# A change to a kernel

A Trainium2 kernel in raw Bass for eight cores. Each change is traced through the code before it is run; then its result is given, and at the end why.

## The inputs

From the reference program:

~~~python
D_MODEL = 1024
BATCH = 4
SEQ = 8192
DEPTH = 1
Q_BLOCK = 128
EPS = 1e-6
FOX_WIDTH = D_MODEL // 2
FOX_HEAD_DIM = 64
FOX_HEADS = FOX_WIDTH // FOX_HEAD_DIM
S5_WIDTH = D_MODEL // 2
S5_GROUP = 16
S5_GROUPS = S5_WIDTH // S5_GROUP
S5_STATE = 64
DT_MIN = 1e-3
DT_MAX = 1e-1
PROJ_SIZES = (FOX_WIDTH, FOX_WIDTH, FOX_WIDTH, FOX_HEADS, FOX_WIDTH,
              S5_WIDTH, S5_WIDTH,
              D_MODEL, D_MODEL)
PROJ_WIDTH = sum(PROJ_SIZES)
def setup_inputs(seed: int = 0) -> dict:
    key = jax.random.key(seed)
    ks = jax.random.split(key, 24)
    D, L, G, P, Cg = D_MODEL, DEPTH, S5_GROUPS, S5_STATE, S5_GROUP
    f32 = jnp.float32
    def nrm(k, shape, fan_in, s=1.0):
        return s * jax.random.normal(k, shape, f32) * fan_in ** -0.5
    x = jax.random.normal(ks[0], (BATCH, SEQ, D), f32)
    c = jax.random.normal(ks[1], (BATCH, D), f32)
    w_ada = nrm(ks[2], (L, D, 3 * D), D, 0.3)
    b_ada = 0.02 * jax.random.normal(ks[3], (L, 3 * D), f32)
    g_norm = 1.0 + 0.05 * jax.random.normal(ks[4], (L, D), f32)
    w_in = nrm(ks[5], (L, D, PROJ_WIDTH), D)
    b_f = 3.0 + 0.5 * jax.random.normal(ks[6], (L, FOX_HEADS), f32)
    n_idx = jnp.arange(P, dtype=f32)
    a_re = -0.5 + 0.01 * jax.random.normal(ks[7], (L, G, P), f32)
    a_im = jnp.broadcast_to(math.pi * n_idx, (L, G, P)) + 0.01 * jax.random.normal(ks[8], (L, G, P), f32)
    log_dt = jax.random.uniform(ks[9], (L, G), f32, math.log(DT_MIN), math.log(DT_MAX))
    b_re = nrm(ks[10], (L, G, P, Cg), 2 * Cg)
    b_im = nrm(ks[11], (L, G, P, Cg), 2 * Cg)
    c_re = nrm(ks[12], (L, G, Cg, P), 2 * P)
    c_im = nrm(ks[13], (L, G, Cg, P), 2 * P)
    d_skip = jax.random.normal(ks[14], (L, S5_WIDTH), f32)
    w_glu = nrm(ks[15], (L, S5_WIDTH, S5_WIDTH), S5_WIDTH)
    b_glu = 0.02 * jax.random.normal(ks[16], (L, S5_WIDTH), f32)
    w_up_a = nrm(ks[17], (L, FOX_WIDTH, D), FOX_WIDTH)
    w_up_b = nrm(ks[18], (L, S5_WIDTH, D), S5_WIDTH)
    w_out = nrm(ks[19], (L, D, D), D)
    g_final = 1.0 + 0.05 * jax.random.normal(ks[20], (D,), f32)
    return {"x": x, "c": c, "w_ada": w_ada, "b_ada": b_ada, "g_norm": g_norm,
            "w_in": w_in, "b_f": b_f, "a_re": a_re, "a_im": a_im, "log_dt": log_dt,
            "b_re": b_re, "b_im": b_im, "c_re": c_re, "c_im": c_im, "d_skip": d_skip,
            "w_glu": w_glu, "b_glu": b_glu, "w_up_a": w_up_a, "w_up_b": w_up_b,
            "w_out": w_out, "g_final": g_final}
~~~

## The kernel

This version passes the check below. Parts that the changes do not touch are left out, as marked.

~~~python
import math
import numpy as np
import ml_dtypes
from contextlib import ExitStack
import concourse.bass as bass
import concourse.mybir as mybir
from concourse.bass_utils import run_bass_kernel_spmd
F32 = mybir.dt.float32
BF16 = mybir.dt.bfloat16
I32 = mybir.dt.int32
AF = mybir.ActivationFunctionType
ALU = mybir.AluOpType
D = 1024
EPS = 1e-6
NCORES = 8
PI = math.pi
C_Q, C_K, C_V, C_F, C_ZA, C_U, C_ZB, C_GA, C_GB = 0, 512, 1024, 1536, 1544, 2056, 2568, 3080, 4104
PW = 5128
GELU_C = 0.7978845608028654
MAGIC = 12582912.0
NCH = 8
NS = 16
T = 8192
KR = 70
TPI = 6.283
# ... lines 26 to 28 left out
    def __init__(self, sem):
        self.sem = sem
        self.n = 0
    def inc(self, ins):
        ins.then_inc(self.sem, 1)
        self.n += 1
        return self.n
def build(NB=8):
    nc = bass.Bass("TRN2", target_bir_lowering=False)
    K = Ctx()
    K.nc = nc
    def din(name, shape, dt=F32):
        return nc.dram_tensor(name, list(shape), dt, kind="ExternalInput").ap()
    def dscr(name, shape, dt):
        return nc.dram_tensor(name, list(shape), dt, kind="Internal").ap()
    K.x = din("x", [T, D])
    K.cT = din("cT", [128, 8])
    K.w_ada = din("w_ada", [D, 3 * D])
    K.bada_col = din("bada_col", [128, 24])
    K.bgate_rep = din("bgate_rep", [128, D])
    K.gn_col = din("gn_col", [128, 8])
    K.w_in = din("w_in", [D, PW])
    K.bf_rep = din("bf_rep", [128, 32])
    K.w_glu = din("w_glu", [512, 512])
    K.bglu_col = din("bglu_col", [128, 4])
    K.w_up_a = din("w_up_a", [512, D])
    K.w_up_b = din("w_up_b", [512, D])
    K.w_out = din("w_out", [D, D])
    K.gfin_rep = din("gfin_rep", [128, D])
    K.s5_lam = din("s5_lam", [32, 2, 2, 64])
    K.s5_ldt = din("s5_ldt", [128, 32])
    K.s5_b = din("s5_b", [128, 32, 16])
    K.s5_bs = din("s5_bs", [128, 32, 16])
    K.s5_c = din("s5_c", [512, 2, 2, 64])
    K.s5_d = din("s5_d", [128, 32])
    K.ident_b = din("ident_b", [128, 128], BF16)
    K.ident_f = din("ident_f", [128, 128])
    K.perm_in = din("perm_b", [128, 128], BF16)
    K.tri_in = din("tri_f", [128, 128])
    K.msk_in = din("msk_b", [128, 128], BF16)
    K.tmask = din("tmask", [128, 128])
    K.nvec = din("nvec", [128, 512])
    K.ones_in = din("ones_rows", [3, T], BF16)
    K.first_in = din("first", [128, 2])
    K.out = nc.dram_tensor("out", [T // 2, D], F32, kind="ExternalOutput").ap()
    K.hT_d = dscr("hT_d", [NCH, 128, 8, 512], BF16)
    K.K_d = dscr("K_d", [8, KR, T], BF16)
    K.Q_d = dscr("Q_d", [8, KR, T // 2], BF16)
    K.V_d = dscr("V_d", [8, 128, 64, 65], BF16)
    K.yaT_d = dscr("yaT_d", [NCH, 128, 4, 512], BF16)
    K.U_d = dscr("U_d", [32, 16, 16, 512], BF16)
    K.M_d = dscr("M_d", [32, 128, 10, 128], BF16)
    K.tab_d = dscr("tab_d", [32, 128, 2, 512], BF16)
    K.y_d = dscr("y_d", [8, 512, 512], BF16)
    K.wo_d = dscr("wo_d", [128, 8, D], BF16)
    with ExitStack() as es:
        K.sem = lambda name: es.enter_context(nc.semaphore(name))
        def sb(name, shape, dt=F32, stack=es):
            return stack.enter_context(nc.sbuf_tensor(name, list(shape), dt))
        def ps(name, shape, dt=F32, stack=es):
            return stack.enter_context(nc.psum_tensor(name, list(shape), dt))
        K.sb = sb
        K.ps = ps
        K.cst = sb("cst", [128, 4])
        K.id_b = sb("id_b", [128, 128], BF16)
        K.id_f = sb("id_f", [128, 128])
        K.perm = sb("perm", [128, 128], BF16)
        K.tri = sb("tri", [128, 128])
        K.msk = sb("msk", [128, 128], BF16)
        K.ones_f = sb("ones_f", [128, 128])
        K.first = sb("first_s", [128, 2])
        K.modc = sb("modc", [128, 16])
        K.acol = sb("acol", [128, 8])
        K.phi = sb("phi", [128, 32])
        K.mag16 = sb("mag16", [128, 32])
# ... lines 104 to 119 left out
def setup(K):
    nc = K.nc
    pe, act, dve, pool, sp = nc.tensor, nc.scalar, nc.vector, nc.gpsimd, nc.sync
    NE = 24
    with ExitStack() as st:
        def sb(name, shape, dt=F32):
            return K.sb(name, shape, dt, st)
        def ps(name, shape, dt=F32):
            return K.ps(name, shape, dt, st)
# ... lines 129 to 183 left out
        N_ADA = 12
        NPQ = 40
# ... lines 186 to 294 left out
        def pool_prog():
            for dst, c0, w in ((K.wk, C_K, 512), (K.wu, C_U, 512), (K.wv, C_V, 512), (K.wf, C_F, 8), (K.wq, C_Q, 512)):
                pool.dma_start(out=dst[:], in_=K.w_in[:, c0:c0 + w].rearrange("(kc p) n -> p kc n", p=128)).then_inc(K.s_wp, 16)
            for i in range(NPQ):
                pool.wait_ge(s_u, i + 1)
                dst = P23[:, :, i, :] if i < 23 else Q17[:, :, i - 23, :]
                pool.tensor_tensor(out=dst, in0=u1[i % 2][:], in1=u2[i % 2][:], op=ALU.add).then_inc(s_pq, 1)
            for b in range(8):
                if b >= 2:
                    pool.wait_ge(s_m[b % 2], 16 * (b // 2))
                if b == 0:
                    pool.wait_ge(s_pq, NPQ)
                pool.tensor_copy(out=M4[b % 2][:, :, 6:8, :].rearrange("p g m q -> p g (m q)"),
                                 in_=Q17[:, 4 * b:4 * b + 4, 1:17, :].rearrange("p g a c -> p g (a c)")).then_inc(s_ca, 1)
        def dve_prog():
            v = Chain(s_v)
            def step(ins):
                v.inc(ins)
                dve.wait_ge(s_v, v.n)
            def reduce_angle(t, ti, tf, x, shift):
                step(dve.tensor_scalar(out=t, in0=x, scalar1=1.0 / (2 * PI), scalar2=64.5 + shift / (2 * PI), op0=ALU.mult, op1=ALU.add))
                step(dve.tensor_copy(out=ti, in_=t))
                step(dve.tensor_copy(out=tf, in_=ti))
                step(dve.tensor_tensor(out=t, in0=t, in1=tf, op=ALU.subtract))
                step(dve.tensor_scalar(out=t, in0=t, scalar1=0.0, scalar2=None, op0=ALU.is_lt))
                step(dve.tensor_tensor(out=tf, in0=tf, in1=t, op=ALU.subtract))
                step(dve.tensor_scalar(out=tf, in0=tf, scalar1=-2 * PI, scalar2=128 * PI + shift, op0=ALU.mult, op1=ALU.add))
                step(dve.tensor_tensor(out=t, in0=x, in1=tf, op=ALU.add))
                dve.tensor_scalar(out=t, in0=t, scalar1=3.14159, scalar2=-3.14159, op0=ALU.min, op1=ALU.max).then_inc(s_arg, 1)
# ... lines 324 to 414 left out
            for b in range(8):
                if b >= 2:
                    dve.wait_ge(s_m[b % 2], 16 * (b // 2))
                M = M4[b % 2]
# ... lines 419 to 440 left out
        def sb(name, shape, dt=F32):
            return K.sb(name, shape, dt, st)
# ... lines 443 to 473 left out
        def act_prog():
            for b in range(8):
                if b >= 2:
                    act.wait_ge(s_st[b % 2], 16 * (b // 2))
                act.wait_ge(s_arg, 2 * b + 1)
                act.activation(out=tcs[b % 2][:, :, 1, :], in_=rr[b % 2][:], func=AF.Sin, scale=TPI).then_inc(s_fun, 1)
                act.wait_ge(s_arg, 2 * b + 2)
                act.activation(out=tcs[b % 2][:, :, 0, :], in_=ra[b % 2][:], func=AF.Sin, scale=-2 * PI, bias=K.cst[:, 2:3]).then_inc(s_fun, 1)
        def dve_prog():
            v = Chain(s_v)
            def step(ins):
                v.inc(ins)
                dve.wait_ge(s_v, v.n)
# ... lines 487 to 512 left out
def proj(K):
    nc = K.nc
    pe, act, dve, pool, sp = nc.tensor, nc.scalar, nc.vector, nc.gpsimd, nc.sync
    with ExitStack() as st:
        def sb(name, shape, dt=F32):
            return K.sb(name, shape, dt, st)
        def ps(name, shape, dt=F32):
            return K.ps(name, shape, dt, st)
# ... lines 521 to 533 left out
        PS_ = sb("p_pairs", [128, 8, 32])
        EX = sb("p_before", [128, 8, 32])
        G = sb("p_G", [128, 4, 8, 16])
# ... lines 537 to 539 left out
        R = hn[0][:, 0:3, 0:512].rearrange("p r (q n) -> p r q n", q=4)
        RN = hn[1][:, 0:3, 0:512].rearrange("p r (q n) -> p r q n", q=4)
        ptr = [ps(f"p_ptr{i}", [128, 2, 512], BF16) for i in range(2)]
        PF = [ps(f"p_pf{i}", [128, 512]) for i in range(5)]
# ... lines 544 to 548 left out
        s_c = K.sem("p_const")
# ... lines 550 to 556 left out
        s_pf = K.sem("p_pf")
# ... lines 558 to 574 left out
        def n_act(i):
            return i // 2 + 1
        def n_dve(i):
            return (i + 1) // 2
# ... lines 579 to 598 left out
        def pool_prog():
            for i in range(2):
                mm = pool.memset(Vs[i][:, :, :, 64:65], 1.0)
            mm.then_inc(s_one, 1)
            pool.wait_ge(s_one, 1)
            for s in range(NS):
                h_t = hT[s % 2]
                if s % 2 == 1:
                    pool.wait_ge(s_hTa, 2 * (s + 1))
                    pool.wait_ge(s_hTd, 2 * (s + 1))
                    pool.dma_start(out=K.hT_d[s // 2], in_=h_t[:]).then_inc(s_hst[s % 2], 16)
                i = at[("K", s, 3)]
                pool.wait_ge(s_pfa, n_act(i))
                pool.wait_ge(s_pfd, n_dve(i))
                for half in range(2):
                    pool.dma_start(out=K.K_d.rearrange("(f a) r n -> a r f n", a=2)[half, 0:64, :, s * 512:(s + 1) * 512],
                                   in_=Ks[s % 2][half * 64:half * 64 + 64]).then_inc(s_kst[s % 2], 16)
                i = at[("V", s, 3)]
                pool.wait_ge(s_pfa, n_act(i))
                pool.wait_ge(s_pfd, n_dve(i))
                pool.dma_start(out=K.V_d[:, :, s * 4:s * 4 + 4, :].rearrange("h p t e -> p h t e"), in_=Vs[s % 2][:]).then_inc(s_vst[s % 2], 16)
                if s % 2 == 1:
                    b = s // 2
                    i = at[("Q", s, 3)]
                    pool.wait_ge(s_pfa, n_act(i))
                    pool.wait_ge(s_pfd, n_dve(i))
                    for half in range(2):
                        pool.dma_start(out=K.Q_d.rearrange("(f a) r n -> a r f n", a=2)[half, 0:64, :, b * 512:(b + 1) * 512],
                                       in_=Qs[b % 2][half * 64:half * 64 + 64]).then_inc(s_qst[b % 2], 16)
            for i in range(2):
                pool.wait_ge(s_kst[i], 32 * 8)
                pool.wait_ge(s_vst[i], 16 * 8)
                pool.wait_ge(s_qst[i], 32 * 4)
            pool.wait_ge(s_hst[1], 16 * 8)
# ... lines 633 to 695 left out
            def copy(dst, src, scale):
                return act.activation(out=dst, in_=src, func=AF.Copy, scale=scale)
            def norm(s):
                x_t = xt[s % 2]
                act.wait_ge(s_x[s % 2], 16 * (s // 2 + 1))
                for t in range(4):
                    if s + t >= 1:
                        act.wait_ge(s_sq, 5 * s + t)
                    act.activation(out=junk[:], in_=x_t[:, t, :], func=AF.Square, accum_out=ss[s % 2][:, t:t + 1]).then_inc(s_sq, 1)
                act.wait_ge(s_sq, 5 * s + 4)
                if s >= 2:
                    act.wait_ge(s_hn, s - 1)
                act.activation(out=rstd[s % 2][:], in_=ss[s % 2][:], func=AF.Sqrt, scale=1.0 / D, bias=K.cst[:, 0:1]).then_inc(s_sq, 1)
# ... lines 709 to 767 left out
        def dve_prog():
            v = Chain(s_v)
            def step(ins):
                v.inc(ins)
                dve.wait_ge(s_v, v.n)
            def copy(dst, src, scale):
                if isinstance(scale, float) and scale == 1.0:
                    return dve.tensor_copy(out=dst, in_=src)
                return dve.tensor_scalar(out=dst, in0=src, scalar1=scale, scalar2=None, op0=ALU.mult)
            def norm(s):
                dve.wait_ge(s_sq, 5 * s + 5)
                dve.reciprocal(out=rstd[s % 2][:], in_=rstd[s % 2][:]).then_inc(s_rs, 1)
                dve.wait_ge(s_rs, s + 1)
                if s >= 2:
                    dve.wait_ge(s_tr, 4 * (s - 1))
                for t in range(4):
                    mm = dve.tensor_scalar(out=hn[s % 2][:, t, :], in0=xt[s % 2][:, t, :], scalar1=rstd[s % 2][:, t:t + 1], scalar2=None, op0=ALU.mult)
                mm.then_inc(s_hn, 1)
            def turned(s, k):
                n = 4 * s + k
                dve.wait_ge(s_tr, n + 1)
                if k == 1 and s >= 2:
                    i = at[("V", s - 2, 3)] + (4 if s % 2 else 0)
                    dve.wait_ge(s_pf, i + 1)
                    dve.wait_ge(s_f, s - 1)
                    if s % 2 == 1:
# ... lines 794 to 799 left out
            def block(s):
                o, ch = s % 2, s // 2
                for j, key in enumerate(uses[at[("K", s, 0)]:at[("V", s, 3)] + 1 + (4 if o else 0)]):
# ... lines 803 to 805 left out
                    if i % 2 == 1:
                        dve.wait_ge(s_pf, i + 1)
                        if kind == "K":
                            if s >= 2:
# ... lines 810 to 831 left out
            step(dve.memset(EX[:, :, 0:1], 0.0))
            dve.wait_ge(s_c, 16)
            norm(0)
            norm(1)
# ... lines 836 to 847 left out
            def by_pair(tile, q, o):
                return tile[:, q].rearrange("p h (c o t) -> p h c o t", c=2, o=2)[:, :, :, o, :]
            def pairs(tile, q):
                return tile[:, :, q * 8:(q + 1) * 8].rearrange("p h (c t) -> p h c t", c=2)
# ... lines 852 to 881 left out
def attn_tiles():
    tiles = []
    for g in range(NCH):
        for h in range(8):
            for kt in range(8 * g):
                tiles.append((g, h, [(kt, 0, 4, 0, False)]))
            P, O = 8 * g, 8 * g + 4
# ... lines 889 to 894 left out
DVE_OPS = {"h": 2, "T": 1, "t1": 1, "t2": 1, "x": 4, "arg": 4, "yo": 1, "nat": 4, "za": 2, "zb": 3, "ua": 1, "ub": 2, "o": 1, "fin": 5}
def plan():
    W = Ctx()
    tiles = attn_tiles()
    W.tiles = tiles
    W.NSLOT = len(tiles) // 2
    W.first = [next(i for i, t in enumerate(tiles) if t[0] * 8 + t[1] == u) for u in range(64)]
    W.last = [W.first[u + 1] - 1 if u + 1 < 64 else len(tiles) - 1 for u in range(64)]
# ... lines 903 to 925 left out
    due = {}
    W.units, W.bank, W.start, W.end = [], {}, {}, {}
    W.before = {}
    W.mm_at = []
    slot, credit = 4, 0.0
    on_bank = [None] * 8
    n_mm = []
    pending = list(order)
    def rate(s):
        return (0.22 if s < 250 else 0.24) if s <= W.NSLOT else 0.95
    n = 0
    while pending or turned:
        if turned and (slot >= turned[0][0] or not pending):
            keys = turned.pop(0)
            slot = max(slot, keys[0])
            pending = keys[1] + pending
        key = pending.pop(0)
        kind = key[0]
        late = slot > W.NSLOT + 1
        bank = n % 2 if not late else min(range(8), key=lambda i: (due[on_bank[i]] if on_bank[i] else -1, i))
# ... lines 946 to 972 left out
        W.end[key] = e
        W.units.append(key)
        W.bank[key] = bank
# ... lines 976 to 1015 left out
    W.n_mm = n_mm
    dve = [e for _, e in sorted(enumerate(dve), key=lambda t: (t[1][0], t[1][1], t[0]))]
    act = [e for _, e in sorted(enumerate(act), key=lambda t: (t[1][0], t[1][1], t[0]))]
    W.end_slot = max(dve[-1][0], act[-1][0], len(n_mm)) + 1
    W.dve_at = [[k for s, _, k in dve if s == a] for a in range(W.end_slot + 1)]
    W.act_at = [[k for s, _, k in act if s == a] for a in range(W.end_slot + 1)]
    W.d1, W.dn, W.an = {}, {}, {}
    c = 0
    for _, _, key in dve:
        W.d1[key] = c + 1
        c += DVE_OPS[key[0]]
        W.dn[key] = c
    for i, (_, _, key) in enumerate(act):
        W.an[key] = i + 1
    W.pf = {key: i + 1 for i, key in enumerate(W.units)}
    return W
def stage2(K):
    nc = K.nc
    pe, act, dve, pool, sp = nc.tensor, nc.scalar, nc.vector, nc.gpsimd, nc.sync
    W = plan()
    tiles, NSLOT, first, last = W.tiles, W.NSLOT, W.first, W.last
    NKV = 4
    with ExitStack() as st:
        def sb(name, shape, dt=F32):
            return K.sb(name, shape, dt, st)
        def ps(name, shape, dt=F32):
            return K.ps(name, shape, dt, st)
        Kc = [sb(f"a_K{i}", [KR, 1024], BF16) for i in range(NKV)]
        Vc = [sb(f"a_V{i}", [128, 8, 65], BF16) for i in range(NKV)]
        Qb = [sb(f"a_Q{i}", [KR, 512], BF16) for i in range(3)]
        pT = [sb(f"a_pT{i}", [128, 1024], BF16) for i in range(3)]
        rec = [sb(f"a_rec{i}", [128, 4]) for i in range(2)]
# ... lines 1048 to 1053 left out
        wua = sb("z_wua", [128, 4, 1024], BF16)
        wub = sb("z_wub", [128, 4, 1024], BF16)
        wgl = sb("z_wgl", [128, 4, 512], BF16)
        wo = sb("z_wo", [128, 8, 1024], BF16)
        hTb = [sb(f"z_hT{i}", [128, 8, 512], BF16) for i in range(2)]
# ... lines 1059 to 1064 left out
        thb = [sb(f"z_th{i}", [128, 512], BF16) for i in range(4)]
        tmp = [sb(f"z_t{i}", [128, 512]) for i in range(4)]
        xj = [sb(f"z_x{i}", [128, D]) for i in range(4)]
        junk = sb("z_junk", [128, D], BF16)
        gfin = sb("z_gfin", [128, D])
        bgl = sb("z_bgl", [128, 4])
        ss2 = [sb(f"z_ss{i}", [128, 4]) for i in range(2)]
        rstd = [sb(f"z_rstd{i}", [128, 4]) for i in range(2)]
        yo = [sb(f"q_y{i}", [128, 512], BF16) for i in range(2)]
        h1 = hTb[1][:].rearrange("p k n -> p (k n)")
        U = [h1[:, i * 1024:(i + 1) * 1024].rearrange("p (d n) -> p d n", d=2) for i in range(2)]
        tb = [h1[:, 2048 + i * 1024:2048 + (i + 1) * 1024].rearrange("p (c n) -> p c n", c=2) for i in range(2)]
        m1 = merged[:].rearrange("p k n -> p (k n)")
        M = [m1[:, i * 1280:(i + 1) * 1280].rearrange("p (m q) -> p m q", m=10) for i in range(2)]
        X = [m1[:, 2560 + i * 512:2560 + (i + 1) * 512].rearrange("p (w n) -> p w n", w=2) for i in range(2)]
        t1, t2 = xj[0][:, 0:512], xj[0][:, 512:1024]
        Z, th5 = xj[1][:, 0:512], xj[1][:, 512:1024]
        xs = [xj[2][:, 0:512], xj[3][:, 0:512]]
        x2 = [xj[2][:, 512:1024], xj[3][:, 512:1024]]
        S = [ps(f"a_S{i}", [128, 1024]) for i in range(2)]
        O = [ps(f"a_O{i}", [128, 512]) for i in range(2)]
        PD = [ps(f"z_pf{i}", [128, 512]) for i in range(2)]
        banks = [PD[0][:], PD[1][:], S[0][:, 0:512], S[0][:, 512:1024], S[1][:, 0:512], S[1][:, 512:1024], O[0][:], O[1][:]]
        s_kv = [K.sem(f"a_kv{i}") for i in range(NKV)]
        s_q = [K.sem(f"a_q{i}") for i in range(3)]
        s_qk = K.sem("a_qk")
        s_exp = K.sem("a_exp")
        s_pv = K.sem("a_pv")
        s_yst = K.sem("a_yst")
        s_pf = K.sem("z_pe")
        s_act = K.sem("z_act")
        s_dve = K.sem("z_dve")
        s_M = [K.sem(f"q_M{i}") for i in range(2)]
        s_y5 = [K.sem(f"q_st{i}") for i in range(2)]
        s_wz = K.sem("z_wz")
        s_wg = K.sem("z_wg")
        s_wu = K.sem("z_wu")
        s_wo = K.sem("z_wo")
        s_c = K.sem("z_const")
        s_bgl = K.sem("z_bgl")
        s_h = [K.sem(f"z_h{i}") for i in range(2)]
        s_ya = K.sem("z_ya")
        s_yb = K.sem("z_yb")
        s_x = [K.sem(f"z_x{i}") for i in range(4)]
        s_out = [K.sem(f"z_out{i}") for i in range(4)]
        pf, an, d1, dn = W.pf, W.an, W.d1, W.dn
        chunks = [(g, h, c) for g in range(NCH) for h in range(8) for c in range(g + 1)]
        chunk_at = {key: i for i, key in enumerate(chunks)}
        chunk_last = [first[g * 8 + h] + 8 * c + 7 if c < g else last[g * 8 + h] for g, h, c in chunks]
        def sp_prog():
            for i, (g, h, c) in enumerate(chunks):
# ... lines 1116 to 1124 left out
                if h == 5 and c == g and g >= 1:
                    sp.wait_ge(s_dve, dn["T", g - 1, 1])
                    sp.dma_start(out=K.yaT_d[g - 1], in_=yaS[:]).then_inc(s_yst, 16)
            sp.wait_ge(s_dve, dn["T", NCH - 1, 1])
            sp.dma_start(out=K.yaT_d[NCH - 1], in_=yaS[:]).then_inc(s_yst, 16)
            for i in range(4):
                sp.wait_ge(s_out[i], 16 * NCH)
        def pool_prog():
            def s5_in(g):
                if g >= 2:
                    pool.wait_ge(s_pf, pf["Y", g - 2])
                    pool.wait_ge(s_dve, dn["x", g - 2])
                pool.dma_start(out=M[g % 2], in_=K.M_d[g]).then_inc(s_M[g % 2], 16)
                pool.dma_start(out=U[g % 2], in_=K.U_d[g].rearrange("(d i) c n -> (i c) d n", d=2)).then_inc(s_M[g % 2], 16)
                pool.dma_start(out=tb[g % 2], in_=K.tab_d[g]).then_inc(s_M[g % 2], 16)
            def weight(dst, src, sem):
                pool.dma_start(out=dst[:], in_=src.rearrange("(kc p) n -> p kc n", p=128)).then_inc(sem, 16)
            def x_in(b, t):
                r0 = (2 * b + 1) * 512 + t * 128
                pool.dma_start(out=xj[t][:], in_=K.x[r0:r0 + 128, :]).then_inc(s_x[t], 16)
            def yb_in(b):
                for fc in range(4):
                    pool.dma_start(out=ybP[:, fc], in_=K.y_d[:, fc * 128:(fc + 1) * 128, b * 64:(b + 1) * 64].rearrange("j p n -> p j n")
                                   ).then_inc(s_yb, 16)
            s5_in(0)
            s5_in(1)
            pool.dma_start(out=bgl[:], in_=K.bglu_col).then_inc(s_c, 16)
            pool.dma_start(out=gfin[:], in_=K.gfin_rep).then_inc(s_c, 16)
            for g in range(2, 34):
                if g < 32:
                    s5_in(g)
                if g == 4:
                    pool.dma_start(out=hTb[0][:], in_=K.hT_d[0]).then_inc(s_h[0], 16)
                    weight(wza, K.w_in[:, C_ZA:C_ZA + 512], s_wz)
                    weight(wzb, K.w_in[:, C_ZB:C_ZB + 512], s_wz)
                    weight(wgl, K.w_glu, s_wz)
                if g == 8:
                    weight(wga, K.w_in[:, C_GA:C_GA + 1024], s_wg)
                    weight(wgb, K.w_in[:, C_GB:C_GB + 1024], s_wg)
                if g == 12:
                    weight(wua, K.w_up_a, s_wu)
                    weight(wub, K.w_up_b, s_wu)
                    pool.dma_start(out=wo[:], in_=K.wo_d).then_inc(s_wo, 16)
                pool.wait_ge(s_dve, dn["yo", g - 2])
                pool.dma_start(out=K.y_d[:, (g - 2) * 16:(g - 1) * 16, :], in_=yo[g % 2][:]).then_inc(s_y5[g % 2], 16)
            for i in range(2):
                pool.wait_ge(s_y5[i], 16 * 16)
            yb_in(0)
            pool.wait_ge(s_yst, 16)
            pool.dma_start(out=yaT[:], in_=K.yaT_d[0]).then_inc(s_ya, 16)
            for t in range(4):
                x_in(0, t)
            for b in range(NCH):
                if b >= 1:
                    for t in range(4):
                        pool.wait_ge(s_dve, dn["fin", b - 1] - 3 + t)
                        n = 4 * (b - 1) + t
                        pool.dma_start(out=K.out[n * 128:(n + 1) * 128, :], in_=xj[t][:]).then_inc(s_out[t], 16)
                if b + 1 < NCH:
                    if b >= 1:
                        pool.wait_ge(s_pf, pf["gb", b - 1, 7])
                    pool.dma_start(out=hTb[(b + 1) % 2][:], in_=K.hT_d[b + 1]).then_inc(s_h[(b + 1) % 2], 16)
                    pool.wait_ge(s_dve, dn["nat", b])
                    yb_in(b + 1)
                    pool.wait_ge(s_dve, dn["za", b, 3])
                    pool.wait_ge(s_yst, 16 * (b + 2))
                    pool.dma_start(out=yaT[:], in_=K.yaT_d[b + 1]).then_inc(s_ya, 16)
# ... lines 1192 to 1196 left out
            for t in range(4):
                pool.wait_ge(s_dve, dn["fin", b] - 3 + t)
                n = 4 * b + t
                pool.dma_start(out=K.out[n * 128:(n + 1) * 128, :], in_=xj[t][:]).then_inc(s_out[t], 16)
        def pe_prog():
# ... lines 1202 to 1225 left out
            def outputs(a):
                pe.wait_ge(s_exp, a + 1)
                for half in range(2):
# ... lines 1229 to 1234 left out
                    if new and u >= 2:
                        pe.wait_ge(s_dve, dn["h", (u - 2) // 8, (u - 2) % 8])
                    o3 = O[u % 2][:, 0:260].rearrange("p (t e) -> p t e", t=4)
                    for j, (kt, i0, nq, off, _) in enumerate(pieces):
# ... lines 1239 to 1243 left out
                    mm.then_inc(s_pv, 1)
            def bank(key):
                if key in W.before:
                    old = W.before[key]
                    if old[0] in ("glu", "ga", "gb"):
                        pe.wait_ge(s_act, an[old])
                    else:
                        old_step = {"S": ("t1",) + old[1:], "W": ("t2",) + old[1:], "Y": ("arg",) + old[1:]}.get(old[0], old)
                        pe.wait_ge(s_dve, d1[old_step])
                elif W.bank[key] >= 2:
                    pe.wait_ge(s_exp, NSLOT)
                    pe.wait_ge(s_dve, dn["h", 7, 7])
                return banks[W.bank[key]]
            def dense():
                for key in W.units:
                    kind = key[0]
                    p = bank(key)
                    if kind in ("S", "W"):
                        g = key[1]
                        w = 0 if kind == "S" else 1
                        pe.wait_ge(s_M[g % 2], 48 * (g // 2 + 1))
                        for d in range(2):
                            u_n = U[g % 2][:, d, :].rearrange("p (o t n) -> p t o n", o=2, n=8)
                            mm = pe.matmul(p, lhsT=M[g % 2][:, 2 * w + d, :], rhs=u_n, start=(d == 0), stop=(d == 1))
                            if d == 1:
                                mm.then_inc(s_pf, 1)
                            yield
                    elif kind == "Y":
                        g = key[1]
                        M_, U_, X_ = M[g % 2], U[g % 2], X[g % 2]
                        pe.matmul(p[:, 0:256], lhsT=M_[:, 4, :], rhs=U_[:, 0, 256:512], start=True, stop=False)
                        yield
                        pe.matmul(p[:, 256:512], lhsT=M_[:, 5, :], rhs=U_[:, 0, 256:512], start=False, stop=False)
                        yield
                        pe.matmul(p[:, 256:512], lhsT=M_[:, 4, :], rhs=U_[:, 1, 256:512], start=False, stop=False)
                        yield
                        pe.wait_ge(s_dve, dn["x", g])
                        for e in range(2):
                            pe.matmul(p[:, e * 256:(e + 1) * 256], lhsT=M_[:, 6 + e, :], rhs=X_[:, 0, :], start=False, stop=False)
                            yield
                            mm = pe.matmul(p[:, e * 256:(e + 1) * 256], lhsT=M_[:, 8 + e, :], rhs=X_[:, 1, :], start=False, stop=(e == 1))
                            if e == 1:
                                mm.then_inc(s_pf, 1)
                            yield
                    elif kind == "T":
                        _, g, w = key
                        pe.wait_ge(s_dve, dn["h", g, 7])
                        pb = p.bitcast(BF16)
                        for i in range(8):
# ... lines 1293 to 1295 left out
                            if i == 7:
                                mm.then_inc(s_pf, 1)
                            yield
                    elif kind == "o":
                        _, b, t, fh = key
                        if t == 0 and fh == 0:
                            pe.wait_ge(s_dve, dn["ub", b, 7])
                            if b == 0:
                                pe.wait_ge(s_wo, 16)
                        for kc in range(8):
                            mm = pe.matmul(p, lhsT=merged[:, kc, t * 128:(t + 1) * 128], rhs=wo[:, kc, fh * 512:(fh + 1) * 512],
                                           start=(kc == 0), stop=(kc == 7))
                            if kc == 7:
                                mm.then_inc(s_pf, 1)
                            yield
                    elif kind in ("glu", "ua", "ub"):
                        _, b, fc = key
                        if kind == "glu" and fc == 0:
                            pe.wait_ge(s_dve, dn["nat", b])
                        if kind == "ua" and fc == 0:
                            pe.wait_ge(s_dve, dn["zb", b, 3])
                            if b == 0:
                                pe.wait_ge(s_wu, 32)
                        wt, y = {"glu": (wgl, ybN), "ua": (wua, yag), "ub": (wub, ybg)}[kind]
                        for kc in range(4):
                            mm = pe.matmul(p, lhsT=wt[:, kc, fc * 128:(fc + 1) * 128], rhs=y[:, kc, :], start=(kc == 0), stop=(kc == 3))
                            if kc == 3:
                                mm.then_inc(s_pf, 1)
                            yield
                    else:
# ... lines 1326 to 1333 left out
                        for kc in range(8):
                            mm = pe.matmul(p, lhsT=wt[:, kc, fc * 128:(fc + 1) * 128], rhs=hTb[b % 2][:, kc, :], start=(kc == 0), stop=(kc == 7))
                            if kc == 7:
                                mm.then_inc(s_pf, 1)
                            yield
            work = dense()
# ... lines 1340 to 1349 left out
        def act_prog():
            def step(key):
                kind = key[0]
                if kind == "s5":
                    g = key[1]
                    act.wait_ge(s_dve, dn["arg", g])
                    if g >= 1:
                        act.wait_ge(s_dve, dn["yo", g - 1])
                    return act.activation(out=th5, in_=x2[g % 2], func=AF.Tanh, scale=GELU_C)
                if kind == "sq":
                    _, b, t = key
                    act.wait_ge(s_dve, dn["o", b, t, 1])
                    if ("sq", b - (t == 0), (t + 3) % 4) in an:
                        act.wait_ge(s_act, an["sq", b - (t == 0), (t + 3) % 4])
                    return act.activation(out=junk[:], in_=xj[t][:], func=AF.Square, accum_out=ss2[b % 2][:, t:t + 1])
                if kind == "rt":
                    b = key[1]
                    act.wait_ge(s_act, an["sq", b, 3])
                    if b >= 2:
                        act.wait_ge(s_dve, dn["fin", b - 2])
                    return act.activation(out=rstd[b % 2][:], in_=ss2[b % 2][:], func=AF.Sqrt, scale=1.0 / D, bias=K.cst[:, 0:1])
                _, b, fc = key
                act.wait_ge(s_pf, pf[key])
                p = banks[W.bank[key]]
                if kind == "za":
                    if fc >= 2:
                        act.wait_ge(s_dve, d1["za", b, fc - 2])
                    elif b >= 1:
                        act.wait_ge(s_dve, dn["ub", b - 1, 7])
                    return act.activation(out=thb[fc % 2][:], in_=p, func=AF.Tanh, scale=0.5)
                if kind == "zb":
                    act.wait_ge(s_dve, d1[("zb", b, fc - 2) if fc >= 2 else ("za", b, fc + 2)])
                    return act.activation(out=thb[fc % 2][:], in_=p, func=AF.Tanh, scale=0.5)
                if kind == "glu":
                    if fc >= 2:
                        act.wait_ge(s_dve, dn["zb", b, fc - 2])
                    elif b >= 1:
                        act.wait_ge(s_dve, dn["ub", b - 1, 7])
                    return act.activation(out=thb[2 + fc % 2][:], in_=p, func=AF.Tanh, scale=0.25, bias=bgl[:, fc:fc + 1])
                act.wait_ge(s_dve, d1["ub", b, fc - 2] if fc >= 2 else dn["zb", b, 3])
                return act.activation(out=thb[2 * (fc % 2) + (0 if kind == "ga" else 1)][:], in_=p, func=AF.Tanh, scale=0.5)
            act.wait_ge(s_bgl, 1)
# ... lines 1392 to 1399 left out
        def dve_prog():
            v = Chain(s_dve)
            def settled(n):
                if v.n > n:
                    dve.wait_ge(s_dve, v.n - n)
            def head(g, h):
                u = g * 8 + h
                dve.wait_ge(s_pv, last[u] + 1)
                o3 = O[u % 2][:, 0:260].rearrange("p (t e) -> p t e", t=4)
                settled(1)
                v.inc(dve.reciprocal(out=rec[u % 2][:], in_=o3[:, :, 64]))
                settled(0)
                if h == 0 and g >= 2:
                    dve.wait_ge(s_pf, pf["T", g - 2, 1])
                v.inc(dve.tensor_tensor(out=yq[g % 2][:, :, h * 64:(h + 1) * 64], in0=o3[:, :, 0:64],
                                        in1=rec[u % 2][:].unsqueeze(2).to_broadcast([128, 4, 64]), op=ALU.mult))
            def turned(g, w):
                key = ("T", g, w)
                dve.wait_ge(s_pf, pf[key])
                if w == 0 and g >= 1:
                    dve.wait_ge(s_yst, 16 * g)
                v.inc(dve.tensor_scalar(out=yaS[:, 2 * w:2 * w + 2, :].rearrange("p f n -> p (f n)"), in0=banks[W.bank[key]].bitcast(BF16),
                                        scalar1=4.0, scalar2=None, op0=ALU.mult))
            def s5_turn(g, w):
                key = ("S" if w == 0 else "W", g)
                dve.wait_ge(s_pf, pf[key])
                settled(0)
                v.inc(dve.tensor_tensor(out=t1 if w == 0 else t2, in0=banks[W.bank[key]], in1=tb[g % 2][:, w, :], op=ALU.mult))
            def s5_scan(g):
                settled(0)
                v.inc(dve.tensor_tensor(out=t1, in0=t1, in1=t2, op=ALU.add))
                settled(0)
                v.inc(dve.tensor_tensor_scan(out=Z, data0=K.mag16[:, g:g + 1].to_broadcast([128, 512]), data1=t1, initial=0.0,
                                             op0=ALU.mult, op1=ALU.add))
                settled(0)
                if g >= 2:
                    dve.wait_ge(s_pf, pf["Y", g - 2])
                z = Z[:, 7:511].rearrange("p (t m) -> p t m", m=8)[:, 0:63:2, :]
                for w in range(2):
                    c = tb[g % 2][:, w, 7:511].rearrange("p (t m) -> p t m", m=8)[:, 0:63:2, :]
                    v.inc(dve.tensor_tensor(out=X[g % 2][:, w, :].rearrange("p (t m) -> p t m", m=8), in0=z, in1=c, op=ALU.mult))
            def s5_arg(g):
                dve.wait_ge(s_pf, pf["Y", g])
                x_, q_ = xs[g % 2], x2[g % 2]
                settled(0)
                v.inc(dve.tensor_copy(out=x_, in_=banks[W.bank["Y", g]]))
                settled(0)
                v.inc(dve.tensor_tensor(out=q_, in0=x_, in1=x_, op=ALU.mult))
                settled(0)
                v.inc(dve.tensor_scalar(out=q_, in0=q_, scalar1=0.044715, scalar2=1.0, op0=ALU.mult, op1=ALU.add))
                settled(0)
                v.inc(dve.tensor_tensor(out=q_, in0=q_, in1=x_, op=ALU.mult))
            def s5_out(g):
                dve.wait_ge(s_act, an["s5", g])
                if g >= 2:
                    dve.wait_ge(s_y5[g % 2], 16 * (g // 2))
                settled(0)
                v.inc(dve.scalar_tensor_tensor(out=yo[g % 2][:].rearrange("p (n e) -> p e n", e=2), in0=th5.rearrange("p (e n) -> p e n", e=2),
                                               scalar=1.0, in1=xs[g % 2].rearrange("p (e n) -> p e n", e=2), op0=ALU.add, op1=ALU.mult))
            def natural(b):
                dve.wait_ge(s_yb, 64 * (b + 1))
                settled(0)
                for fc in range(4):
                    v.inc(dve.tensor_copy(out=ybN[:, fc, :].rearrange("p (n j) -> p j n", j=8), in_=ybP[:, fc]))
            def za(b, fc):
                dve.wait_ge(s_act, an["za", b, fc])
                dve.wait_ge(s_ya, 16 * (b + 1))
                settled(1)
                v.inc(dve.scalar_tensor_tensor(out=tmp[fc % 2][:], in0=thb[fc % 2][:], scalar=1.0, in1=banks[W.bank["za", b, fc]],
                                               op0=ALU.add, op1=ALU.mult))
                settled(0)
                if fc == 0 and b >= 1:
                    dve.wait_ge(s_pf, pf["ub", b - 1, 7])
                v.inc(dve.tensor_tensor(out=yag[:, fc, :], in0=tmp[fc % 2][:], in1=yaT[:, fc, :], op=ALU.mult))
            def zb(b, fc):
                dve.wait_ge(s_act, an["zb", b, fc])
                settled(1)
                v.inc(dve.scalar_tensor_tensor(out=tmp[fc % 2][:], in0=thb[fc % 2][:], scalar=1.0, in1=banks[W.bank["zb", b, fc]],
                                               op0=ALU.add, op1=ALU.mult))
                dve.wait_ge(s_act, an["glu", b, fc])
                settled(1)
                v.inc(dve.scalar_tensor_tensor(out=tmp[2 + fc % 2][:], in0=thb[2 + fc % 2][:], scalar=1.0, in1=ybN[:, fc, :],
                                               op0=ALU.add, op1=ALU.mult))
                settled(0)
                v.inc(dve.tensor_tensor(out=ybg[:, fc, :], in0=tmp[fc % 2][:], in1=tmp[2 + fc % 2][:], op=ALU.mult))
            def up(name, b, fc):
                k = 0 if name == "ua" else 1
                dve.wait_ge(s_pf, pf[name, b, fc])
                dve.wait_ge(s_act, an["ga" if k == 0 else "gb", b, fc])
                settled(1)
# ... lines 1490 to 1492 left out
                if k == 1:
                    settled(0)
                    if fc == 0 and b >= 1:
                        dve.wait_ge(s_pf, pf["o", b - 1, 3, 1])
                    v.inc(dve.tensor_tensor(out=merged[:, fc, :], in0=tmp[2 * (fc % 2)][:], in1=t_[:], op=ALU.add))
            def residual(b, t, fh):
                key = ("o", b, t, fh)
                fs = slice(fh * 512, (fh + 1) * 512)
                dve.wait_ge(s_x[t], 16 * (b + 1))
                dve.wait_ge(s_pf, pf[key])
                v.inc(dve.tensor_tensor(out=xj[t][:, fs], in0=xj[t][:, fs], in1=banks[W.bank[key]], op=ALU.add))
            def final(b):
                dve.wait_ge(s_act, an["rt", b])
                settled(0)
                v.inc(dve.reciprocal(out=rstd[b % 2][:], in_=rstd[b % 2][:]))
                settled(0)
                for t in range(4):
                    v.inc(dve.scalar_tensor_tensor(out=xj[t][:], in0=xj[t][:], scalar=rstd[b % 2][:, t:t + 1], in1=gfin[:],
                                                   op0=ALU.mult, op1=ALU.mult))
            dve.wait_ge(s_c, 32)
            dve.tensor_scalar(out=bgl[:], in0=bgl[:], scalar1=0.5, scalar2=None, op0=ALU.mult).then_inc(s_bgl, 1)
            for a in range(W.end_slot + 1):
                for key in W.dve_at[a]:
                    kind = key[0]
                    n0 = v.n
                    if kind == "h":
                        head(*key[1:])
                    elif kind == "T":
                        turned(*key[1:])
# ... lines 1522 to 1564 left out
def token_rows(jc):
    own = 2 * np.arange(32) + jc
    return own - 1, own
def gather_rows(jc):
    _, own = token_rows(jc)
    return (own[:, None] * 128 + np.arange(128)[None, :]).reshape(-1)
def core_inputs(inp, b, NB=8, jc=0):
# ... lines 1572 to 1582 left out
    s5d = np.tile(d.T[None, :, :], (8, 1, 1)).reshape(128, 32)
    x = np.asarray(inp["x"][b], f).reshape(64, 128, D)
    before, own = token_rows(jc)
# ... lines 1586 to 1614 left out
_NC_CACHE = {}
def kernel(**inputs):
    if 0 not in _NC_CACHE:
        _NC_CACHE[0] = build()
    nc = _NC_CACHE[0]
    in_maps = [core_inputs(inputs, c // 2, 8, c % 2) for c in range(NCORES)]
    res = run_bass_kernel_spmd(nc, in_maps, core_ids=list(range(NCORES)))
    out = np.empty((4, 32, 2, 128, D), np.float32)
    for c in range(NCORES):
        out[c // 2, :, c % 2] = np.asarray(res.results[c]["out"], np.float32).reshape(32, 128, D)
    return out.reshape(4, T, D)
~~~

## The check

Each version is built for the chip and then run in the instruction-level simulator with its race detector on. The run must end, and the outputs must be finite and agree with the reference within bounds. A version can fail by a data race, a semaphore race, a deadlock, NaN or inf, wrong values, a read of memory that it has not written, or a refusal by the build. The simulator fills memory that was never written with NaN and refuses most reads of bytes that still belong to an earlier tile.

## Change 1, to the kernel above

~~~diff
--- before.py
+++ after.py
@@ -932,7 +932,7 @@
     n_mm = []
     pending = list(order)
     def rate(s):
-        return (0.22 if s < 250 else 0.24) if s <= W.NSLOT else 0.95
+        return (0.18 if s < 300 else 0.24) if s <= W.NSLOT else 0.95
     n = 0
     while pending or turned:
         if turned and (slot >= turned[0][0] or not pending):
@@ -1035,6 +1035,7 @@
     W = plan()
     tiles, NSLOT, first, last = W.tiles, W.NSLOT, W.first, W.last
     NKV = 4
+    NSET = 4
     with ExitStack() as st:
         def sb(name, shape, dt=F32):
             return K.sb(name, shape, dt, st)
@@ -1071,12 +1072,14 @@
         ss2 = [sb(f"z_ss{i}", [128, 4]) for i in range(2)]
         rstd = [sb(f"z_rstd{i}", [128, 4]) for i in range(2)]
         yo = [sb(f"q_y{i}", [128, 512], BF16) for i in range(2)]
-        h1 = hTb[1][:].rearrange("p k n -> p (k n)")
-        U = [h1[:, i * 1024:(i + 1) * 1024].rearrange("p (d n) -> p d n", d=2) for i in range(2)]
-        tb = [h1[:, 2048 + i * 1024:2048 + (i + 1) * 1024].rearrange("p (c n) -> p c n", c=2) for i in range(2)]
+        wo1 = wo[:].rearrange("p k n -> p (k n)")
+        homes = [wo1[:, 0:3328], wo1[:, 4096:7424],
+                 wua[:].rearrange("p k n -> p (k n)")[:, 0:3328], wub[:].rearrange("p k n -> p (k n)")[:, 0:3328]]
+        M = [s[:, 0:1280].rearrange("p (m q) -> p m q", m=10) for s in homes]
+        U = [s[:, 1280:2304].rearrange("p (d n) -> p d n", d=2) for s in homes]
+        tb = [s[:, 2304:3328].rearrange("p (c n) -> p c n", c=2) for s in homes]
         m1 = merged[:].rearrange("p k n -> p (k n)")
-        M = [m1[:, i * 1280:(i + 1) * 1280].rearrange("p (m q) -> p m q", m=10) for i in range(2)]
-        X = [m1[:, 2560 + i * 512:2560 + (i + 1) * 512].rearrange("p (w n) -> p w n", w=2) for i in range(2)]
+        X = [m1[:, i * 512:(i + 1) * 512].rearrange("p (w n) -> p w n", w=2) for i in range(2)]
         t1, t2 = xj[0][:, 0:512], xj[0][:, 512:1024]
         Z, th5 = xj[1][:, 0:512], xj[1][:, 512:1024]
         xs = [xj[2][:, 0:512], xj[3][:, 0:512]]
@@ -1094,7 +1097,7 @@
         s_pf = K.sem("z_pe")
         s_act = K.sem("z_act")
         s_dve = K.sem("z_dve")
-        s_M = [K.sem(f"q_M{i}") for i in range(2)]
+        s_M = [K.sem(f"q_M{i}") for i in range(NSET)]
         s_y5 = [K.sem(f"q_st{i}") for i in range(2)]
         s_wz = K.sem("z_wz")
         s_wg = K.sem("z_wg")
@@ -1102,6 +1105,7 @@
         s_wo = K.sem("z_wo")
         s_c = K.sem("z_const")
         s_bgl = K.sem("z_bgl")
+        s_gf = K.sem("z_gfin")
         s_h = [K.sem(f"z_h{i}") for i in range(2)]
         s_ya = K.sem("z_ya")
         s_yb = K.sem("z_yb")
@@ -1131,12 +1135,13 @@
                 sp.wait_ge(s_out[i], 16 * NCH)
         def pool_prog():
             def s5_in(g):
-                if g >= 2:
-                    pool.wait_ge(s_pf, pf["Y", g - 2])
-                    pool.wait_ge(s_dve, dn["x", g - 2])
-                pool.dma_start(out=M[g % 2], in_=K.M_d[g]).then_inc(s_M[g % 2], 16)
-                pool.dma_start(out=U[g % 2], in_=K.U_d[g].rearrange("(d i) c n -> (i c) d n", d=2)).then_inc(s_M[g % 2], 16)
-                pool.dma_start(out=tb[g % 2], in_=K.tab_d[g]).then_inc(s_M[g % 2], 16)
+                i = g % NSET
+                if g >= NSET:
+                    pool.wait_ge(s_pf, pf["Y", g - NSET])
+                    pool.wait_ge(s_dve, dn["x", g - NSET])
+                pool.dma_start(out=M[i], in_=K.M_d[g]).then_inc(s_M[i], 16)
+                pool.dma_start(out=U[i], in_=K.U_d[g].rearrange("(d i) c n -> (i c) d n", d=2)).then_inc(s_M[i], 16)
+                pool.dma_start(out=tb[i], in_=K.tab_d[g]).then_inc(s_M[i], 16)
             def weight(dst, src, sem):
                 pool.dma_start(out=dst[:], in_=src.rearrange("(kc p) n -> p kc n", p=128)).then_inc(sem, 16)
             def x_in(b, t):
@@ -1146,30 +1151,36 @@
                 for fc in range(4):
                     pool.dma_start(out=ybP[:, fc], in_=K.y_d[:, fc * 128:(fc + 1) * 128, b * 64:(b + 1) * 64].rearrange("j p n -> p j n")
                                    ).then_inc(s_yb, 16)
-            s5_in(0)
-            s5_in(1)
             pool.dma_start(out=bgl[:], in_=K.bglu_col).then_inc(s_c, 16)
-            pool.dma_start(out=gfin[:], in_=K.gfin_rep).then_inc(s_c, 16)
-            for g in range(2, 34):
-                if g < 32:
-                    s5_in(g)
-                if g == 4:
+            for g in range(NSET):
+                s5_in(g)
+            pool.dma_start(out=gfin[:], in_=K.gfin_rep).then_inc(s_gf, 16)
+            for g in range(32):
+                pool.wait_ge(s_dve, dn["yo", g])
+                pool.dma_start(out=K.y_d[:, g * 16:(g + 1) * 16, :], in_=yo[g % 2][:]).then_inc(s_y5[g % 2], 16)
+                if g + NSET < 32:
+                    s5_in(g + NSET)
+                if g == 6:
                     pool.dma_start(out=hTb[0][:], in_=K.hT_d[0]).then_inc(s_h[0], 16)
                     weight(wza, K.w_in[:, C_ZA:C_ZA + 512], s_wz)
+                if g == 10:
                     weight(wzb, K.w_in[:, C_ZB:C_ZB + 512], s_wz)
                     weight(wgl, K.w_glu, s_wz)
-                if g == 8:
+                if g == 14:
                     weight(wga, K.w_in[:, C_GA:C_GA + 1024], s_wg)
+                if g == 20:
                     weight(wgb, K.w_in[:, C_GB:C_GB + 1024], s_wg)
-                if g == 12:
+                if g == 30:
+                    pool.wait_ge(s_pf, pf["Y", 30])
+                    pool.wait_ge(s_dve, dn["x", 30])
                     weight(wua, K.w_up_a, s_wu)
-                    weight(wub, K.w_up_b, s_wu)
-                    pool.dma_start(out=wo[:], in_=K.wo_d).then_inc(s_wo, 16)
-                pool.wait_ge(s_dve, dn["yo", g - 2])
-                pool.dma_start(out=K.y_d[:, (g - 2) * 16:(g - 1) * 16, :], in_=yo[g % 2][:]).then_inc(s_y5[g % 2], 16)
             for i in range(2):
                 pool.wait_ge(s_y5[i], 16 * 16)
             yb_in(0)
+            pool.wait_ge(s_pf, pf["Y", 31])
+            pool.wait_ge(s_dve, dn["x", 31])
+            weight(wub, K.w_up_b, s_wu)
+            pool.dma_start(out=wo[:], in_=K.wo_d).then_inc(s_wo, 16)
             pool.wait_ge(s_yst, 16)
             pool.dma_start(out=yaT[:], in_=K.yaT_d[0]).then_inc(s_ya, 16)
             for t in range(4):
@@ -1261,16 +1272,16 @@
                     if kind in ("S", "W"):
                         g = key[1]
                         w = 0 if kind == "S" else 1
-                        pe.wait_ge(s_M[g % 2], 48 * (g // 2 + 1))
+                        pe.wait_ge(s_M[g % NSET], 48 * (g // NSET + 1))
                         for d in range(2):
-                            u_n = U[g % 2][:, d, :].rearrange("p (o t n) -> p t o n", o=2, n=8)
-                            mm = pe.matmul(p, lhsT=M[g % 2][:, 2 * w + d, :], rhs=u_n, start=(d == 0), stop=(d == 1))
+                            u_n = U[g % NSET][:, d, :].rearrange("p (o t n) -> p t o n", o=2, n=8)
+                            mm = pe.matmul(p, lhsT=M[g % NSET][:, 2 * w + d, :], rhs=u_n, start=(d == 0), stop=(d == 1))
                             if d == 1:
                                 mm.then_inc(s_pf, 1)
                             yield
                     elif kind == "Y":
                         g = key[1]
-                        M_, U_, X_ = M[g % 2], U[g % 2], X[g % 2]
+                        M_, U_, X_ = M[g % NSET], U[g % NSET], X[g % 2]
                         pe.matmul(p[:, 0:256], lhsT=M_[:, 4, :], rhs=U_[:, 0, 256:512], start=True, stop=False)
                         yield
                         pe.matmul(p[:, 256:512], lhsT=M_[:, 5, :], rhs=U_[:, 0, 256:512], start=False, stop=False)
@@ -1424,7 +1435,7 @@
                 key = ("S" if w == 0 else "W", g)
                 dve.wait_ge(s_pf, pf[key])
                 settled(0)
-                v.inc(dve.tensor_tensor(out=t1 if w == 0 else t2, in0=banks[W.bank[key]], in1=tb[g % 2][:, w, :], op=ALU.mult))
+                v.inc(dve.tensor_tensor(out=t1 if w == 0 else t2, in0=banks[W.bank[key]], in1=tb[g % NSET][:, w, :], op=ALU.mult))
             def s5_scan(g):
                 settled(0)
                 v.inc(dve.tensor_tensor(out=t1, in0=t1, in1=t2, op=ALU.add))
@@ -1436,7 +1447,7 @@
                     dve.wait_ge(s_pf, pf["Y", g - 2])
                 z = Z[:, 7:511].rearrange("p (t m) -> p t m", m=8)[:, 0:63:2, :]
                 for w in range(2):
-                    c = tb[g % 2][:, w, 7:511].rearrange("p (t m) -> p t m", m=8)[:, 0:63:2, :]
+                    c = tb[g % NSET][:, w, 7:511].rearrange("p (t m) -> p t m", m=8)[:, 0:63:2, :]
                     v.inc(dve.tensor_tensor(out=X[g % 2][:, w, :].rearrange("p (t m) -> p t m", m=8), in0=z, in1=c, op=ALU.mult))
             def s5_arg(g):
                 dve.wait_ge(s_pf, pf["Y", g])
@@ -1503,13 +1514,15 @@
                 v.inc(dve.tensor_tensor(out=xj[t][:, fs], in0=xj[t][:, fs], in1=banks[W.bank[key]], op=ALU.add))
             def final(b):
                 dve.wait_ge(s_act, an["rt", b])
+                if b == 0:
+                    dve.wait_ge(s_gf, 16)
                 settled(0)
                 v.inc(dve.reciprocal(out=rstd[b % 2][:], in_=rstd[b % 2][:]))
                 settled(0)
                 for t in range(4):
                     v.inc(dve.scalar_tensor_tensor(out=xj[t][:], in0=xj[t][:], scalar=rstd[b % 2][:, t:t + 1], in1=gfin[:],
                                                    op0=ALU.mult, op1=ALU.mult))
-            dve.wait_ge(s_c, 32)
+            dve.wait_ge(s_c, 16)
             dve.tensor_scalar(out=bgl[:], in0=bgl[:], scalar1=0.5, scalar2=None, op0=ALU.mult).then_inc(s_bgl, 1)
             for a in range(W.end_slot + 1):
                 for key in W.dve_at[a]:
~~~

### Trace

1. The hunks, in order.
   - `rate`: early dense pace 0.22 until slot 250 becomes 0.18 until slot 300.
   - `NSET = 4`: four input sets for the S5 groups.
   - `homes`: sets 0 and 1 lie in `wo`, set 2 in `wua`, set 3 in `wub`. `M`, `U`, `tb` are views there. `X` moves to `merged` elements 0:1024.
   - `s_M` has four semaphores, and `s_gf` is new.
   - `s5_in` indexes modulo 4 and waits on group `g - NSET`.
   - Pool order: `bgl`, four sets, `gfin`; then for each group wait `yo`, store, refill. The weight loads move; `wua` comes at g=30, `wub` and `wo` after `yb_in(0)`.
   - PE and DVE use `g % NSET` for `M`, `U`, `tb`.
   - `final(0)` waits `s_gf`; the DVE opening wait on `s_c` drops to 16.

2. Shapes. `wo` is [128, 8, 1024], so its flat view has 8192 elements; sets occupy 0:3328 and 4096:7424. `wua` and `wub` have 4096 each, and 3328 fits. Within a set M is 0:1280 (10 x 128), U 1280:2304 (2 x 512), tb 2304:3328 (2 x 512). The pieces are disjoint and start at even byte addresses. X takes 512 elements twice, inside the region that previously reached element 3584 of `merged`. No SBUF tensor is added, so no space sum is needed. Matmul operands remain bf16 in SBUF at partition 0.

3. Is each refill ordered after the readers? For g=4: `pool.wait_ge(s_pf, pf["Y", g - NSET])` is Y of group 0, and `dn["x", 0]` is the last DVE read of `tb[0]`. Y(0) on PE waits `dn["x", 0]`, so S and W of group 0 were issued earlier; the Trainium skill's TensorE page says matmuls complete in program order, so the Y count covers their reads of M and U. For g=17, set 1, the wait is on group 13, also set 1. For g=31, set 3, it is on group 27. Slots match.

4. Can the `s_M` wait be met by other increments? Group 0 needs 48 on `s_M[0]`, group 4 needs 96, group 28 needs `48 * (28 // 4 + 1)` = 384. Three DMAs of 16 feed each step, and group 4's are issued only after Y(0), itself behind the 48 wait. No later DMA can fill the earlier count. The skill's DMA page warns of in-flight transfers sharing a semaphore; here the wait is for the full sum of all those outstanding, and that is sound.

5. Are the weights written before the sets are finished? `wua` is home 2, whose groups are 2, 6, ..., 30. At g=30 `s5_in(34)` is not called since 34 is not below 32, and the load waits `pf["Y", 30]` and `dn["x", 30]`. `wub` is home 3, last group 31; it waits Y 31 and x 31. `wo` holds sets 0 and 1, last groups 28 and 29, covered by the same waits because both counters are cumulative. The last S5 DMA into each home was itself waited for by PE before that Y.

6. Are the weights complete before use? `ua` with b=0 waits `s_wu` 32: 16 from `wua` plus 16 from `wub`. The unit `o` waits `s_wo` 16. Both totals are unchanged.

7. Does the pool order close a cycle? Old: while waiting for yo(g), inputs up to g+2 had been issued. New: while waiting for yo(0), groups 0 to 3 are in; while waiting for yo(g), groups up to g+3 are in. The refill of g+4 waits on Y(g) and x(g), both before yo(g). PE therefore lacks no input that the old order had given it at the same point. At the end yo(28) to yo(31) need no new refill.

8. Could a later weight load block S5 work on PE? The waits on `s_wz` and `s_wg` are in omitted lines of `dense`, and so is the unit order in `plan`. The loads now follow yo(6), yo(10), yo(14), yo(20). For a cycle, a `za` or gate unit must precede some S5 unit in the PE stream. The printed lines limit this: before the late phase `bank = n % 2`, and a `za` bank is freed only after `za` on DVE, which waits `s_ya`; pool issues that DMA only after all 32 `yo`. An S5 unit two places behind a `za` would have deadlocked in the old version too. One trailing unit is not excluded by this, but it would be at group 31, with all loads up to yo(20) long issued if the earlier groups finish normally; `wzb` at 10 and `wgb` at 20 need only earlier groups. No cycle appears.

9. Output buffer: `s5_out(g)` for g=2 waits `s_y5[0]` at 16, raised by the store of group 0, which pool issues after yo(0) only. For g=31 it waits `s_y5[1]` at 240, the fifteen stores of groups 1 to 29. The final `16 * 16` per parity matches sixteen stores.

10. Removed aliases. `hTb[1]` no longer holds U and tb, so its load at b=0, which has no wait, overwrites nothing live. `merged` is first written by `ub` of block 0, which follows the glu and `nat` chain, hence all `yo`, hence all reads of X. X's own reuse still waits `pf["Y", g - 2]`. The x loads into `xj` come after every `yo`.

11. Constants. Only `bgl` raises `s_c`, to 16, and the DVE waits for exactly that before scaling. `gfin` is read in `final` alone among printed lines; b=0 waits `s_gf` 16, and later blocks follow on the same queue. A hidden wait on `s_c` at 32 would hang, but ACT's printed entry uses `s_bgl`, and no printed line shows such a wait.

12. Rate. The change shifts slots; PE, DVE and ACT lists, counts `pf`, `dn`, `an` and `bank`/`before` are all derived from the same plan. By slot 300 the integrated rate falls from 67 to 54, so S5 finishes later and the following blocks begin later. `bank()` still guards banks 2 to 7 with `s_exp` and `dn["h", 7, 7]`, or with the previous owner. Part of `plan` is left out, so an internal order problem cannot be excluded wholly, yet nothing printed depends on the old constants. yaT loads wait `s_yst`, which a delay only makes easier to meet.

13. Weighing. No printed line gives a fault. The riskiest access is the weight DMA over live S5 sets in `wua`, `wub` and `wo`; it is closed by the waits on Y and x of groups 30 and 31. The remaining doubt is a reordered schedule from the new pace, which would show as a deadlock. The forecast is that the version passes.

Verdict before the run: it passes the check (chance of passing: 86 in 100).

### Result

The version passed the check. It also gave the right result on a Trainium2 chip.

## Why change 1 passed

A near version failed with a semaphore race:

~~~text
SemaphoreRace: Pool (I-28673) increments semaphore 190:z_const from 16 to 32 and is not ordered after DVE (I-29092)'s wait for it >= 16, which can be met by Pool (I-28660) (incremented it to 16) and also by this update: on hardware the wait may pass after either.
~~~

From that version to this one:

~~~diff
--- before.py
+++ after.py
@@ -1106,4 +1106,5 @@
         s_c = K.sem("z_const")
         s_bgl = K.sem("z_bgl")
+        s_gf = K.sem("z_gfin")
         s_h = [K.sem(f"z_h{i}") for i in range(2)]
         s_ya = K.sem("z_ya")
@@ -1154,5 +1155,5 @@
             for g in range(NSET):
                 s5_in(g)
-            pool.dma_start(out=gfin[:], in_=K.gfin_rep).then_inc(s_c, 16)
+            pool.dma_start(out=gfin[:], in_=K.gfin_rep).then_inc(s_gf, 16)
             for g in range(32):
                 pool.wait_ge(s_dve, dn["yo", g])
@@ -1515,5 +1516,5 @@
                 dve.wait_ge(s_act, an["rt", b])
                 if b == 0:
-                    dve.wait_ge(s_c, 32)
+                    dve.wait_ge(s_gf, 16)
                 settled(0)
                 v.inc(dve.reciprocal(out=rstd[b % 2][:], in_=rstd[b % 2][:]))
~~~

The place most easily broken is the pair of constant loads. Both `bgl` and `gfin` once raised `s_c`, and the DVE waited for the sum, 32. The change lowers the opening wait to `dve.wait_ge(s_c, 16)`, so that DVE need not stand behind four S5 sets. That is sound only if nothing else raises `s_c` without being ordered after that wait or after the increments that it counts.

`pool.dma_start(out=gfin[:], in_=K.gfin_rep).then_inc(s_gf, 16)` keeps it so: one DMA, 16 counts, one meaning.

In the near version the `gfin` load still raised `s_c`. Pool I-28673 takes `z_const` from 16 to 32, and nothing orders it after DVE I-29092's wait for 16 or after the increments of the `bgl` load. The wait could thus pass on `gfin` counts while `bgl` was still landing, and `bgl[:]` would then be scaled from partly stale bytes. Pool's issue order does not help: the Trainium skill's DMA page says two DMAs in flight on one semaphore can fill each other's count. The rule comes from the message and that page.

The weight DMAs into the S5 homes are held by `pool.wait_ge(s_pf, pf["Y", 30])`, `pool.wait_ge(s_pf, pf["Y", 31])` and the matching `dn["x", ...]` waits.

The trace in hindsight. The forecast was right. Step 11 decided it: only `bgl` raises `s_c`, and `final(0)` waits on `s_gf`. It did not name the mixed count that a shared `s_c` would allow.

Step 9's count holds: for g=31 `16 * (g // 2)` is 16 * 15 = 240, and the odd groups from 1 to 29 are fifteen.

Step 8 leaned on left-out lines for the unit order, and step 12 on the unseen part of `plan`. The pass settles the deadlock doubt in both for this schedule.

To carry over. When a wait is lowered to the count of one DMA, check that no other DMA still raises that semaphore without being ordered after the wait or after the increments that it counts; failing that, a load needed later takes its own semaphore.
